# A change to a kernel

A Trainium2 kernel in raw Bass. Each change is traced through the code before it is run; then its result is given, and at the end why.

## The inputs

From the reference program:

~~~python
D_MODEL = 1024
BATCH = 1
SEQ = 256
DEPTH = 2
DEC_BATCH = 1
DEC_SEQ = 64
PAST_LEN = 128
CHUNK = 64
Q_BLOCK = 128
HEAD_DIM = 64
MIX_WIDTH = D_MODEL
H_MEM = 4
MEM_WIDTH = H_MEM * HEAD_DIM
SELF_WIDTH = MIX_WIDTH - MEM_WIDTH
H_A = SELF_WIDTH // (2 * HEAD_DIM)
H_B = SELF_WIDTH // HEAD_DIM
N_MEM = 256
N_BUCKETS = 32
REL_MAX_DIST = 128
D_FF = ((8 * D_MODEL // 3 + 127) // 128) * 128
N_A = DEPTH // 2
N_B = DEPTH - N_A
EPS = 1e-6
NEG_INF = -1e30
SCALE = HEAD_DIM ** -0.5
kernel_name = 'yoco_diff_fox_streaming_step'
~~~

The reference program's inputs, by name, type and shape:

~~~text
x_prompt: float32 [1, 256, 1024]
x_sample: float32 [1, 64, 1024]
mem_prompt: float32 [1, 256, 1024]
cache_a_k: float32 [1, 1, 128, 6, 2, 64]
cache_a_v: float32 [1, 1, 128, 6, 128]
cache_b_k: float32 [1, 128, 12, 64]
cache_b_v: float32 [1, 128, 12, 64]
cache_b_logf: float32 [1, 128, 12]
cache_mem_k: float32 [2, 1, 256, 4, 64]
cache_mem_v: float32 [2, 1, 256, 4, 64]
rel_table: float32 [32, 6]
g_ffn1: float32 [2, 1024]
w_ffn1_in: float32 [2, 1024, 5632]
w_ffn1_out: float32 [2, 2816, 1024]
g_attn: float32 [2, 1024]
g_ffn2: float32 [2, 1024]
w_ffn2_in: float32 [2, 1024, 5632]
w_ffn2_out: float32 [2, 2816, 1024]
w_out: float32 [2, 1024, 1024]
g_mem: float32 [2, 1024]
w_mkv: float32 [2, 1024, 512]
g_qm: float32 [2, 64]
g_km: float32 [2, 64]
w_in_a: float32 [1, 1024, 2560]
g_qa: float32 [1, 64]
g_ka: float32 [1, 64]
lam_q1: float32 [1, 64]
lam_k1: float32 [1, 64]
lam_q2: float32 [1, 64]
lam_k2: float32 [1, 64]
g_sub: float32 [1, 128]
w_in_b: float32 [1, 1024, 1024]
g_qb: float32 [1, 64]
g_kv: float32 [1024]
w_kv: float32 [1024, 1548]
b_f: float32 [12]
g_kb: float32 [64]
~~~

## The kernel

This version passes the check below. Parts that the changes do not touch are left out, as marked.

~~~python
import math
from contextlib import ExitStack
import concourse.bass as bass
import numpy as np
from concourse import mybir
F32 = mybir.dt.float32
F32R = mybir.dt.float32r
ALU = mybir.AluOpType
ACT = mybir.ActivationFunctionType
AX = mybir.AxisListType
P = 128
D = 1024
KD = D // P
D_FF = 2816
KF = D_FF // P
ROWS_P, ROWS_S, PAST, N_MEM = 256, 64, 128, 256
R = ROWS_P + ROWS_S
HD = 64
H_A, H_B, H_MEM = 6, 12, 4
N_BUCKETS = 32
EPS = 1e-6
SCALE = HD ** -0.5
NEG = -1e30
LAM_INIT = 0.8 - 0.6 * math.exp(-0.3 * 0)
BLK = KD * 256
BLK_OUT = (KF // 2) * P
NREL = ROWS_P + P - 1
GAIN = {n: KD * i for i, n in enumerate(
    ["mem0", "mem1", "ffn1_0", "attn_0", "ffn2_0", "kv", "ffn1_1", "attn_1", "ffn2_1"])}
HGAIN = {n: 9 * KD + i for i, n in enumerate(
    ["qa", "ka", "qm0", "qm1", "km0", "km1", "qb", "kb", "sub"])}
NGAIN = 9 * KD + 9
STAGES = [("in0", 11, 44, KD), ("mkv0", 1, 4, KD), ("mkv1", 1, 4, KD), ("out0", 8, 8, 0), ("pa", 5, 20, KD), ("wo0", 2, 8, 0),
          ("in1", 11, 44, KD), ("out1", 8, 8, 0), ("kv", 3, 12, KD),
          ("in2", 11, 44, KD), ("out2", 8, 8, 0), ("pb", 2, 8, KD), ("wo1", 2, 8, 0),
          ("in3", 11, 44, KD), ("out3", 8, 8, 0)]
PAIR0, TILE0, XN0 = {}, {}, {}
_n = _t = _x = 0
for _name, _pairs, _tiles, _xs in STAGES:
    PAIR0[_name], TILE0[_name], XN0[_name] = _n, _t, _x
    _n, _t, _x = _n + _pairs, _t + _tiles, _x + _xs
NEXT = {a[0]: b[0] for a, b in zip(STAGES, STAGES[1:])}
KIND = {"mkv": BLK, "in": BLK, "out": BLK_OUT, "pa": BLK, "pb": BLK, "wo": BLK, "kv": BLK}
def block_size(stage):
    return KIND[stage.rstrip("0123456789")]
NORM = {"in0": 0, "mkv0": 1, "pa": 2, "in1": 3, "kv": 4, "pb": 5, "in3": 6}
HNORM = {"mkv0": (0, 2, 0), "mkv1": (1, 2, 2), "pa_k": (2, 6, 4), "pa_q": (3, 6, 10), "pa_m": (4, 2, 16),
         "sub": (5, 6, 18), "kv": (6, 6, 24), "pb_m": (7, 2, 30), "pb_q": (8, 6, 32)}
IN_MS = ("pa_q", "pb_m")
HEAD_FREE = {"mkv0": 0, "mkv1": 1, "pa_k": 2, "pa_q": 2, "pa_m": 3, "sub": 5, "kv": 6, "pb_m": 7, "pb_q": 7}
AUX0 = {"mkv0": 0}
AUX0["mkv1"] = AUX0["mkv0"] + 2 + 2
AUX0["pa_k"] = AUX0["mkv1"] + 2 + 2
AUX0["pa_q"] = AUX0["pa_k"] + 6
AUX0["pa_v"] = AUX0["pa_q"] + 4
AUX0["pa_q4"] = AUX0["pa_v"] + 5
AUX0["pa_m"] = AUX0["pa_q4"] + 2
AUX0["kv"] = AUX0["pa_m"] + 2
AUX0["dec"] = AUX0["kv"] + 1 + 6 + 1 + 6
AUX0["pb_m"] = AUX0["dec"] + 2
WF = KD * HD + HD
def offsets(sizes):
    at, table = 0, {}
    for name, n in sizes:
        table[name] = (at, n)
        at += n
    return table, at
EARLY_AT, EARLY = offsets([("gain", NGAIN), ("ones_d", 1), ("eps", 1), ("ident", P)])
SELECT_AT, SELECT = offsets([("selq", 14 + P), ("selo", 15 + P), ("spread", 8 * P)])
LATE_AT, LATE = offsets([("causal", 256), ("zero", 1), ("bf", H_B), ("clf", H_B)])
CHUNKED = [(0, 0, 0, 0, 64), (1, 0, 64, 128, 128), (2, 0, 192, 256, 192), (3, 1, 0, 512, 256), (4, 1, 256, 768, 192)]
def attention_units(layer):
    heads, memory = [], []
    for t in range(6):
        if layer == 0:
            heads.append(dict(kind="diff", tile=t, q=[t] * 5, segs=CHUNKED,
                              turn=[(0, 0, 0), (128, 1, 64), (256, 2, 128), (384, 2, 256),
# ... lines 78 to 93 stand in the diff
LAST = len(START) - 1
HALF_AT = {3: 0, 4: 1}
ROW_BANK = [4, 5, 2, 3, 4, 5]
STORED = {"in1": 16 * 6, "in2": 16 * 7}
UNITS = [attention_units(0), attention_units(1)]
NU = len(UNITS[0])
EW = 1024
DEC = 832
DEC_HI = 640
def encoder_kernel(nc, a):
    ctx = ExitStack()
    with ctx:
        def sb(name, shape, dt=F32, where=ctx):
            return where.enter_context(nc.sbuf_tensor(name, shape, dt))
        def sem(name):
            return ctx.enter_context(nc.semaphore(name))
        raw = [sb(f"raw{s}", [P, BLK]) for s in range(2)]
        whi = [sb(f"whi{s}", [P, BLK], F32R) for s in range(2)]
        wlo = [sb(f"wlo{s}", [P, BLK], F32R) for s in range(2)]
        x = sb("x", [P, KD, R])
        with ExitStack() as region:
            ew12 = sb("ew12", [P, 2, EW], F32, region)
            sb("between", [P, EW], F32, region)
        xhi = sb("xhi", [P, KD, R], F32R)
        xlo = sb("xlo", [P, KD, R], F32R)
        with ExitStack() as region:
            hhi = sb("hhi", [P, KF, R], F32R, region)
            hlo = sb("hlo", [P, KF, R], F32R, region)
        with ExitStack() as region:
            wfs = sb("wfs", [P, WF], F32R, region)
        with ExitStack() as region:
            sb("below", [P, 14 * R], F32, region)
            dec = sb("dec", [P, DEC], F32R, region)
        qk = sb("qk", [P, 14, R])
        vT = sb("vT", [P, 6, R])
        mixhi = sb("mixhi", [P, KD, R], F32R)
        mixlo = sb("mixlo", [P, KD, R], F32R)
        with ExitStack() as region:
            sb("beneath", [P, 8 * R], F32, region)
            memt = sb("memt", [P, KD, N_MEM], F32, region)
        with ExitStack() as region:
            sb("under", [P, 4 * 640], F32, region)
        qz = sb("qz", [P, 8, 5, P])
        rt0, rt1, rt2 = sb("rt0", [P, R]), sb("rt1", [P, R]), sb("rt2", [P, R])
        with ExitStack() as region:
            turns = sb("turns", [P, DEC + DEC_HI], F32R, region)
        with ExitStack() as region:
            gate = sb("gate", [P, 2, R], F32, region)
            silu = sb("silu", [P, 2, R], F32, region)
            up = sb("up", [P, 2, R], F32, region)
            hid = sb("hid", [P, 2, R], F32, region)
            lz = sb("lz", [P, 3, H_B], F32, region)
            lt = sb("lt", [P, 6, 3, H_B], F32, region)
            sq = sb("sq", [P, 2, R], F32, region)
            wf = sb("wf", [P, WF], F32, region)
        pt = sb("pt", [P, 2, EW])
        ew0 = sb("ew0", [P, EW])
        dg = sb("dg", [P, 2, 5, HD])
        idd = sb("idd", [P, HD])
        hsq = sb("hsq", [P, R])
        ew = [ew0[:], ew12[:, 0], ew12[:, 1]]
        hsq_hi = sb("hsq_hi", [P, 2, R], F32R)
        hsq_lo = sb("hsq_lo", [P, 2, R], F32R)
        with ExitStack() as region:
# ... lines 158 to 180 left out
        r = sb("r", [P, R])
        rs = sb("rs", [P, R], F32R)
        early = sb("early", [P, EARLY])
        select = sb("select", [P, SELECT], F32R)
        late = sb("late", [P, LATE])
        gsub = sb("gsub", [P, 1])
        lam = sb("lam", [P, 4])
        nb = sb("nb", [P, 2, 5])
        sm = sb("sm", [P, 2, 5])
        rc = sb("rc", [P, 2, 5])
        lf = sb("lf", [P, 3, H_B])
        lf8 = sb("lf8", [P, 4, H_B])
        lf8_hi = sb("lf8_hi", [P, 3 * H_B + P], F32R)
        lf8_lo = sb("lf8_lo", [P, 3 * H_B + P], F32R)
        zT = qk[0:H_B, 13, :]
        scratch = nc.dram_tensor("bias_scratch", [64, H_A, NREL + 1], F32, kind="Internal").ap()
        banks = [ctx.enter_context(nc.psum_tensor(f"bank{i}", [P, 512], F32)) for i in range(6)]
        aux = [banks[4], banks[5]]
        OB = ctx.enter_context(nc.psum_tensor("outs", [P, 1024], F32))
        MS, HS = OB[:, 0:512], OB[:, 512:1024]
        def part(array, offsets, name):
            o, n = offsets[name]
            return array[:, o:o + n]
        ident, gain, ones_d, epsc = (part(early, EARLY_AT, n) for n in ("ident", "gain", "ones_d", "eps"))
        selq, selo, spread = (part(select, SELECT_AT, n) for n in ("selq", "selo", "spread"))
        causal, zero, bfb, clf = (part(late, LATE_AT, n) for n in ("causal", "zero", "bf", "clf"))
        def out_tile_of(t):
            return qk[:, t if t < 6 else t + 6, :]
        def tile_a(j):
            return qk[:, 6 + j, :] if j < 6 else qk[:, j - 6, :] if j < 12 else vT[:, j - 12, :] if j < 18 else qk[:, j - 6, :]
        def tile_b(j):
            return qk[:, 6 + j, :] if j < 2 else qk[:, j - 2, :]
        def pair_of(column):
            return spread[:, column * P:(column + 1) * P]
        landed = [sem(f"landed{s}") for s in range(2)]
        hi_ready = [sem(f"hi_ready{s}") for s in range(2)]
        lo_ready = [sem(f"lo_ready{s}") for s in range(2)]
        half_used = sem("half_used")
        acc_ready = sem("acc_ready")
        acc_free = sem("acc_free")
        xn_hi = sem("xn_hi")
        xn_lo = sem("xn_lo")
        sq_ready = sem("sq_ready")
        ssum_step = sem("ssum_step")
        ms_ready = sem("ms_ready")
        root = sem("root")
        r_ready = sem("r_ready")
        hsq_ready = sem("hsq_ready")
        hsq_raw = sem("hsq_raw")
        hlo_ready = sem("hlo_ready")
        hstat = sem("hstat")
        hr_ready = sem("hr_ready")
        aux_ready = sem("aux_ready")
        aux_free = sem("aux_free")
        silu_out = sem("silu_out")
        hid_ready = sem("hid_ready")
        hh_ready = sem("hh_ready")
        hl_ready = sem("hl_ready")
        s_ready = sem("s_ready")
        s_taken = sem("s_taken")
        exp_done = sem("exp_done")
        rc_ready = sem("rc_ready")
        w_ready = sem("w_ready")
        w_first = sem("w_first")
# ... lines 245 to 250 stand in the diff
        o_taken = sem("o_taken")
        mix_hi = sem("mix_hi")
        mix_lo = sem("mix_lo")
        sub_row = sem("sub_row")
        sub_scaled = sem("sub_scaled")
        sub_hi = sem("sub_hi")
        sub_lo = sem("sub_lo")
        sub_rest = sem("sub_rest")
        zeroed = sem("zeroed")
        d_turns = sem("d_turns")
        dec_hi = sem("dec_hi")
        lf_step = sem("lf_step")
        lf_act = sem("lf_act")
        lf_ready = sem("lf_ready")
        wf_hi_ready = sem("wf_hi_ready")
        wf_lo_ready = sem("wf_lo_ready")
        lam_sum = sem("lam_sum")
        lam_exp = sem("lam_exp")
        trel_ready = sem("trel_ready")
        bias_in = sem("bias_in")
        dve_chain = sem("dve_chain")
        d_mem = sem("d_mem")
        d_piece = [sem(f"d_piece{q}") for q in range(LAST)]
        d_piece1 = [sem(f"d_piece1{q}") for q in range(LAST)]
        piece1_hi = sem("piece1_hi")
        ones_there = sem("ones_there")
        d_third = sem("d_third")
        first_half = sem("first_half")
        third_hi = sem("third_hi")
        third_lo = sem("third_lo")
        piece1_lo = sem("piece1_lo")
        piece_hi = sem("piece_hi")
        wo_half = sem("wo_half")
        kv_half = sem("kv_half")
        mkv_half = sem("mkv_half")
        hs_ready = sem("hs_ready")
        hs_free = sem("hs_free")
        wo_half_lo = sem("wo_half_lo")
        piece_lo = sem("piece_lo")
        d_early = sem("d_early")
        d_x = [sem(f"d_x{q}") for q in range(LAST + 1)]
        d_const = sem("d_const")
        d_cache_a = sem("d_cache_a")
        d_cache_b = sem("d_cache_b")
        d_scratch = sem("d_scratch")
        d_bias = sem("d_bias")
        d_out = sem("d_out")
        const_loads = [(select, a["select"]), (late, a["late"]), (hot, a["hot"]), (table, a["table"]),
                       (lamv, a["lamv"])]
        CONST = 16 * len(const_loads)
        weights = {"mkv0": a["w_mkv"][0:2], "mkv1": a["w_mkv"][2:4], "pa": a["w_in_a"], "pb": a["w_in_b"],
                   "kv": a["w_kv"], "wo0": a["w_out"][0:4], "wo1": a["w_out"][4:8],
                   "in0": a["w_ffn1_in"][0:22], "in1": a["w_ffn2_in"][0:22],
                   "in2": a["w_ffn1_in"][22:44], "in3": a["w_ffn2_in"][22:44],
                   "out0": a["w_ffn1_out"][0:16], "out1": a["w_ffn2_out"][0:16],
                   "out2": a["w_ffn1_out"][16:32], "out3": a["w_ffn2_out"][16:32]}
        block = ctx.enter_context(nc.Block())
        @block.sync
        def _(sp):
            def load_pair(stage, i, n):
                size = block_size(stage)
                for s in range(2):
                    if not isinstance(n, int) or n >= 1:
                        sp.wait_ge(lo_ready[s], n)
# ... lines 315 to 396 left out
        def _(pe):
# ... lines 398 to 433 left out
            def head_broadcast(hn, f0, w, tiles=None):
                idx, s_n, _ = HNORM[hn]
# ... lines 436 to 440 left out
            def turn_slot(f, src, blocks):
                wait_aux(f)
                for v, lo, n, at in blocks:
                    last = nc.tensor.transpose(aux[f % 2][0:n, at:at + P], src[:, v, lo:lo + n], ident[:])
                last.then_inc(aux_ready, 1)
            def turn_values(f0, src, tiles, chunks):
                f = f0
                for lo, n in chunks:
                    for v0 in range(0, tiles, 4):
                        turn_slot(f, src, [(v, lo, n, (v - v0) * P) for v in range(v0, min(v0 + 4, tiles))])
# ... lines 451 to 563 left out
                            if first and q == 0:
                                def each(k, slot=slot):
                                    pe.wait_ge(hl_ready, h0 + slot * (KF // 2) + k + 1)
                            last = product(banks[q][:, 0:R], slot, 0, P,
                                           range(slot * (KF // 2), KF), KF // 2,
                                           lambda k: hhi[:, k, :], lambda k: hlo[:, k, :],
                                           slot == 0, slot == 1, each)
                            last.then_inc(acc_ready if slot else half_used, 1)
                        if after:
                            after(2 * i + q)
                body(0, True)
                if after:
                    for i in range(1, 4):
                        body(i, False)
                else:
                    with pe.Fori(1, 4) as i:
                        body(i, False)
            def attention(layer):
                units, u0 = UNITS[layer], NU * layer
                def scores(i):
                    if i >= len(units):
                        return
                    unit, u = units[i], u0 + i
                    pair = banks[2 * (i % 2):2 * (i % 2) + 2]
                    last_of = {seg[1]: n for n, seg in enumerate(unit["segs"])}
                    for n, (c, b, at, _, keys) in enumerate(unit["segs"]):
                        first = n == 0 or unit["segs"][n - 1][1] != b
                        qt, out = unit["q"][n], pair[b][:, at:at + keys]
                        stationary = qz[:, qt, c, :]
                        fox = unit["kind"] == "fox"
                        if first and i >= 2 and not fox:
                            pe.wait_ge(s_taken, 2 * (u - 2) + b + 1)
                        if fox and n == 0:
                            pe.wait_ge(s_taken, 2 * (u - 2) + 2)
                            for bank, lo, w in ((0, 0, 384), (1, 384, 448)):
                                mm(pair[bank][:, 0:w], pair_of(unit["tile"]), dec[:, lo:lo + w], start=True, stop=False)
                        t = unit["tile"]
                        if layer:
                            for h in range(2):
                                own = slice(HD * h, HD * h + HD)
                                q = qk[own, qt, 64 * c:64 * c + 64]
                                if fox:
                                    keyed = [(kbT[own, t, 0:keys], 0)] if c < 4 else [
                                        (ckT[own, t, :], 0), (kbT[own, t, ROWS_P:R], PAST)]
                                elif unit["kind"] == "mem":
                                    keyed = [(kmT[own, layer, t - 6, :], 0)]
                                else:
                                    keyed = [(cmk[own, qt - 6, :], 0)]
                                for k, to in keyed:
                                    last = mm(pair[b][own, at + to:at + to + k.shape[-1]], q, k, start=not fox,
                                              stop=not fox or last_of[b] == n and to == keyed[-1][1])
                        elif unit["kind"] == "mem":
                            last = mm(out, stationary, kmT[:, layer, t - 6, :], start=True, stop=True)
                        elif unit["kind"] == "mem_s":
                            last = mm(out, stationary, cmk[:, qt - 6, :], start=True, stop=True)
                        else:
                            k = qk[:, 6 + t, :]
                            if c < 4:
                                last = mm(out, stationary, k[:, 0:keys], start=True, stop=True)
                            else:
                                mm(out[:, 0:PAST], stationary, ckT[:, t, :], start=True, stop=True)
                                last = mm(out[:, PAST:keys], stationary, k[:, ROWS_P:R], start=True, stop=True)
                        if last_of[b] == n:
                            last.then_inc(s_ready, 1)
# ... lines 628 to 633 stand in the diff
                            if diff:
                                pe.wait_ge(w_ready, 2 * u + 1)
                            else:
                                pe.wait_ge(w_first, u - 5)
                            if layer == 0 or i >= 3:
                                pe.wait_ge(pads_clear, 3 * layer + min(i + 1 - 3 * layer, 3))
                            pe.wait_ge(aux_free, aux_by[layer][i])
# ... lines 641 to 647 stand in the diff
                                pe.wait_ge(w_second, u - 5)
                        rows = ew[u % 3][:, at:at + P]
                        if diff:
                            last = mm(aux[to // 256][:, to % 256:to % 256 + HD], rows, dg[:, u % 2, b, :],
# ... lines 652 to 663 stand in the diff
                    two = [slice(0, HD), slice(HD, P)]
                    def weights_of(lo, n, h):
                        return w[:, lo:lo + n * P].rearrange("p (c e r) -> p c e r", c=n, e=2)[:, :, h, :]
# ... lines 667 to 677 stand in the diff
                                          start=c == 0, stop=c == 1)
# ... lines 679 to 684 stand in the diff
                                          start=start, stop=stop)
                    else:
                        q = HD
                        mm(OB[:, 0:4 * q], vrow[:, 0, own], w[:, 0:4 * q], start=True, stop=False)
                        mm(OB[:, 2 * q:4 * q], vrow[:, 1, own], w[:, 4 * q:6 * q], start=False, stop=True)
                        mm(OB[:, 4 * q:5 * q], cv[:, own], w[:, 6 * q:7 * q], start=True, stop=False)
                        last = mm(OB[:, 4 * q:5 * q], vrow[:, 2, own], w[:, 7 * q:8 * q], start=False, stop=True)
                    last.then_inc(av_done, 1)
                def sub_rows(tiles):
                    for t in tiles:
                        if t == 0:
                            pe.wait_ge(hr_ready, HNORM["sub"][0] + 1)
                            pe.wait_ge(s_taken, 18)
                        if t >= 4:
                            pe.wait_ge(sub_scaled, t - 3)
                        mm(banks[ROW_BANK[t]][:, 0:R], spread[:, HD * t:HD * t + 1].broadcast_to([P, P]),
                           rs[:, 0:R], start=True, stop=True).then_inc(sub_row, 1)
                def between():
                    pe.wait_ge(pt_first, u0 + step[0] + 1)
                    pe.wait_ge(pt_second, u0 + step[0] + 1)
                step = [0]
                def run_heads_first():
                    pe.wait_ge(acc_free, TILE0["pa"] + 20)
                    scores(1)
                    for i in range(len(units)):
                        step[0] = i
                        turns_of(i)
                        scores(i + 2)
                        if i == 0:
                            between()
                            head_broadcast("pa_q", AUX0["pa_q4"] + 1, R, [5])
                        if i in (2, 3):
                            between()
                            head_broadcast("pa_m", AUX0["pa_m"] + i - 2, R, [i - 2])
                        if i == 7:
                            head_stat("sub", 5, R)
                        values(i)
                        if i == 8:
                            sub_rows(range(4))
                        if i == 0:
                            head_stat("pa_m", 0, R)
                            head_stat("pa_m", 1, R)
                        if i == 2:
                            head_stat("sub", 0, R)
                        if 2 <= i <= 5:
                            head_stat("sub", i - 1, R)
                def query_row(j):
                    pe.wait_ge(hr_ready, HNORM["pb_q"][0] + 1)
                    if j:
                        pe.wait_ge(hs_free, j)
                    mm(HS[:, 0:R], pair_of(j), rs[:, 0:R], start=True, stop=True).then_inc(hs_ready, 1)
                def run_memory_first():
                    turns_of(0)
                    pe.wait_ge(acc_free, TILE0["pb"] + 8)
                    scores(1)
                    head_stat("pb_q", 4, R)
                    head_stat("pb_q", 5, R)
                    values(0)
                    scores(2)
                    turns_of(1)
                    query_row(0)
                    values(1)
                    pe.wait_ge(hs_free, 1)
                    query_row(1)
# ... lines 749 to 833 left out
            V_CHUNKS = [(0, P), (P, P), (256, 64)]
            pe.wait_ge(ones_there, 1)
            for _ in range(15):
# ... lines 837 to 866 left out
            scores_b, attention_b, _ = attention(1)
# ... lines 868 to 906 left out
            def tail_kv(i, j):
                f = AUX0["kv"] + 1
                if i == 1 and j < 3:
                    if j == 0:
                        pe.wait_ge(acc_free, TILE0["kv"] + 12)
                    lo, n = V_CHUNKS[j]
                    turn_slot(f + 2 * j, vT, [(v, lo, n, v * P) for v in range(4)])
                    turn_slot(f + 2 * j + 1, vT, [(v, lo, n, (v - 4) * P) for v in (4, 5)])
                if i == 1 and j == 3:
                    f += 6
                    wait_aux(f)
                    for c, lo in enumerate((0, 128, 192)):
                        last = nc.tensor.transpose(aux[f % 2][:, 16 * c:16 * c + H_B], zT[:, lo:lo + P],
# ... lines 920 to 961 left out
        def _(act):
# ... lines 963 to 972 left out
            def split_half(stage, q):
                slot, half = q // 2, slice(q % 2 * BLK // 2, (q % 2 + 1) * BLK // 2)
# ... lines 975 to 977 left out
                nc.scalar.activation(whi[slot][:, half], raw[slot][:, half], ACT.Copy
# ... lines 979 to 1052 left out
                        act.wait_ge(hid_ready, m0 + 2 * i + c + 1)
                        settle()
                        nc.scalar.activation(hhi[:, bass.ds(2 * i + c, 1), :], hid[:, c:c + 1, :], ACT.Copy
                                             ).then_inc(hh_ready, 1)
                if after:
                    for i in range(4):
                        body(i, None)
                        after(i)
                with act.Fori(4 if after else 0, 10) as i:
                    body(i, None)
                body(10, block_size(NEXT[stage]))
            def ffn_out(stage, gname, xn, after=None):
                n0, t0 = PAIR0[stage], TILE0[stage]
                def body(i, size):
                    for q in range(2):
                        d = 2 * i + q
                        nsz = size if (size is not None and q == 1) else BLK_OUT
                        if nsz:
                            split_hi(0, n0 + d + 1, nsz, half_used, hu0[stage] + d + 1)
                        last = isinstance(i, int) and d == 7
                        if nsz and not last:
                            split_hi(1, n0 + d + 1, nsz, acc_ready, t0 + d + 1)
                        if xn:
                            act.wait_ge(ssum_step, KD * NORM[xn] + d - 1)
                            act.wait_ge(acc_free, t0 + d + 1)
                            settle()
                            nc.scalar.activation(xhi[:, bass.ds(d, 1), :], x[:, bass.ds(d, 1), :],
                                                 ACT.Identity, scale=gain[:, bass.ds(GAIN[gname] + d, 1)]
                                                 ).then_inc(xn_hi, 1)
                            nc.scalar.activation(sq[:, q, :], x[:, bass.ds(d, 1), :].rearrange("p o r -> p (o r)"),
                                                 ACT.Square).then_inc(sq_ready, 1)
                        if nsz and last:
                            split_hi(1, n0 + d + 1, nsz, acc_ready, t0 + d + 1)
                if after:
                    for i in range(3):
                        body(i, None)
                        after(2 * i + 1)
                else:
                    with act.Fori(0, 3) as i:
                        body(i, None)
                body(3, block_size(NEXT[stage]) if stage in NEXT else 0)
            def mix_out(stage, layer, gname, xn):
                n0, t0 = PAIR0[stage], TILE0[stage]
                for j in range(8):
                    pair, slot, col = j // 4, (j // 2) % 2, j % 2
                    if j == 0:
                        split_hi(0, n0 + 1, BLK, acc_ready, t0 + 2)
                    act.wait_ge(acc_free, t0 + j + 1)
                    input_hi(x[:, j, :], xhi[:, j, :], gname, j)
                    stream_square(NORM[xn], j, x[:, j, :], R)
                    if col == 1 and j > 1:
                        split_hi(slot, n0 + pair + 1, BLK, acc_ready, t0 + j + 1)
            def attention(layer):
                units, u0 = UNITS[layer], NU * layer
                def exps(i, bank):
                    if i >= len(units):
                        return
                    unit, u = units[i], u0 + i
                    act.wait_ge(s_taken, 2 * u + bank + 1)
                    for n, (_, b, _, at, keys) in enumerate(unit["segs"]):
                        if b == bank:
                            v = ew[u % 3][:, at:at + keys]
                            last = nc.scalar.activation(v, v, ACT.Exp, bias=nb[:, u % 2, n:n + 1], scale=-1.0,
                                                        accum_out=sm[:, u % 2, n:n + 1])
# ... lines 1117 to 1123 stand in the diff
                    nc.scalar.activation(pt[:, u % 2, 0:w], aux[0][:, 0:w], ACT.Copy).then_inc(pt_first, 1)
                def out_hi(i):
                    unit, u = units[i], u0 + i
                    t = unit["tile"]
                    act.wait_ge(o_taken, u + 1)
                    if unit["kind"] == "diff":
                        head_square("sub", t, out_tile_of(t), R)
                    elif unit["kind"] == "mem_s":
                        nc.scalar.activation(mixhi[:, 6:8, ROWS_P:R], qk[:, 12:14, ROWS_P:R], ACT.Copy
                                             ).then_inc(mix_hi, 1)
                    else:
                        w = R if unit["kind"] == "fox" else ROWS_P
                        nc.scalar.activation(mixhi[:, t, 0:w], out_tile_of(t)[:, 0:w], ACT.Copy
                                             ).then_inc(mix_hi, 1)
                def sub_tiles_hi(tiles):
                    for t in tiles:
                        act.wait_ge(sub_scaled, t + 1)
                        nc.scalar.activation(mixhi[:, t, :], out_tile_of(t), ACT.Copy).then_inc(sub_hi, 1)
                def first_exps():
                    exps(0, 0)
                    exps(0, 1)
                def out_copy(i):
                    unit, u = units[i], u0 + i
                    act.wait_ge(av_done, u + 1)
                    if unit["kind"] == "mem_s":
                        dst, o = qk[:, 12:14, ROWS_P:R], OB[:, 0:P].rearrange("p (c r) -> p c r", c=2)
                    else:
                        w = R if unit["kind"] == "fox" else ROWS_P
                        dst, o = out_tile_of(unit["tile"])[:, 0:w], OB[:, 0:w]
                    nc.scalar.activation(dst, o, ACT.Copy).then_inc(o_taken, 1)
# ... lines 1154 to 1159 stand in the diff
                    for i in range(len(units)):
                        if i < 7:
                            exps(i + 1, 1)
                        copy_first(i)
                        if i == 7:
                            exps(8, 1)
                            head_root("sub", R)
                        if 1 <= i < 7:
                            out_hi(i - 1)
                        if i == 1:
                            head_root("pa_m", R)
                        exps(i + 2, 0)
                        if i in HALF_AT:
                            split_half("wo0", HALF_AT[i])
                        if i == 8:
                            copy_rest(8)
                    out_hi(6)
                    out_hi(7)
                    split_half("wo0", 2)
                    out_hi(8)
                    sub_tiles_hi(range(6))
                    split_half("wo0", 3)
                def run_memory_first():
                    copy_first(0)
                    exps(1, 0)
                    exps(1, 1)
                    head_root("pb_q", R)
                    copy_first(1)
                    copy_rest(1)
                    out_hi(0)
                    exps(2, 0)
                    exps(2, 1)
                    out_copy(1)
                    out_hi(1)
                    exps(3, 0)
                    exps(3, 1)
                    copy_first(2)
                    copy_rest(2)
                    exps(4, 0)
                    out_copy(2)
                    out_hi(2)
                    for i in range(3, len(units)):
                        if i < 7:
                            exps(i + 1, 1)
                        if i >= 4:
                            out_copy(i - 1)
                        copy_first(i)
                        if i == 7:
                            exps(8, 1)
                        if i >= 4:
                            out_hi(i - 1)
                        if 4 <= i < 6:
                            split_half("wo1", i - 4)
                        exps(i + 2, 0)
                        if i == 7:
                            split_half("wo1", 2)
                            split_half("wo1", 3)
                    out_hi(len(units) - 1)
                return first_exps, run_memory_first if layer else run_heads_first
            hu0 = {"out0": 0, "out1": 8, "out2": 16, "out3": 24}
            act.dma_start(early[:], a["early"]).then_inc(d_early, 16)
            act.dma_start(raw[1][:, 0:256], weights["in0"][1][:, 0:256]).then_inc(d_piece1[0], 16)
            nc.scalar.preload_act_table_set("natural_log_exp_and_others")
            act.wait_ge(d_early, 16)
# ... lines 1224 to 1299 left out
            def decays_hi(j):
# ... lines 1301 to 1303 left out
                for q, (lo, w) in enumerate(((0, 384), (384, 448))):
                    f = AUX0["dec"] + q
                    act.wait_ge(aux_ready, f + 1)
                    nc.scalar.activation(dec[0:H_B, lo:lo + w], aux[f % 2][0:H_B, 0:w], ACT.Copy
# ... lines 1308 to 1315 left out
        def _(dve):
# ... lines 1317 to 1328 left out
            def split_half(stage, q):
                slot, half = q // 2, slice(q % 2 * BLK // 2, (q % 2 + 1) * BLK // 2)
# ... lines 1331 to 1335 left out
                tt(wlo[slot][:, half], raw[slot][:, half], f32(whi[slot][:, half]), ALU.subtract
# ... lines 1337 to 1345 left out
            def row_norm(stage, w):
                v, half = newton(MS[:, 0:w], P, w, (rt0, rt1, rt2))
                stt(out=r[:, 0:w], in0=v, scalar=-3.0, in1=half, op0=ALU.add, op1=ALU.mult).then_inc(r_ready, 1)
                dve.wait_ge(r_ready, NORM[stage] + 1)
            def head_root(hn, w, tmp=(rt0, rt1, rt2)):
                src = MS if hn in IN_MS else HS
                v, half = newton(src[0:64, 0:w], 64, w, tmp)
                val = tmp[0]
                stt(out=val[0:64, 0:w], in0=v, scalar=-3.0, in1=half, op0=ALU.add, op1=ALU.mult)
                link(stt(out=rs[0:64, 0:w], in0=v, scalar=-3.0, in1=half, op0=ALU.add, op1=ALU.mult))
# ... lines 1356 to 1361 left out
            def query_blocks(src, t, g, scale, used=aux_free):
                for e in range(2):
                    half = slice(HD * e, HD * e + HD)
                    last = stt(out=qz[half, t, :, HD * e:HD * e + HD],
                               in0=src[half, :].rearrange("p (c r) -> p c r", c=5), scalar=g[half, :],
                               in1=scale[half, 0:R].rearrange("p (c r) -> p c r", c=5), op0=ALU.mult, op1=ALU.mult)
# ... lines 1368 to 1371 left out
            def take_values(f0, tiles, chunks, dst):
                f = f0
                for c, (_, n) in enumerate(chunks):
# ... lines 1375 to 1385 left out
            def input_lo(src, at, k, w, lo=xlo, hi=xhi):
                stt(out=lo[:, k, 0:w], in0=src, scalar=gain[:, at:at + 1], in1=f32(hi[:, k, 0:w]),
                    op0=ALU.mult, op1=ALU.subtract).then_inc(xn_lo, 1)
            def inputs_lo(stage, gname, src, w, lo=xlo, hi=xhi, tiles=range(KD)):
                for k in tiles:
                    dve.wait_ge(xn_hi, XN0[stage] + k + 1)
                    input_lo(src(k), GAIN[gname] + k, k, w, lo, hi)
# ... lines 1393 to 1499 left out
            def attention(layer):
                units, u0 = UNITS[layer], NU * layer
                def maxima(i, bank):
# ... lines 1503 to 1505 left out
                    if bank == 0 and u >= 3:
                        dve.wait_ge(pt_ready, u - 2)
                    dve.wait_ge(s_ready, 2 * u + bank + 1)
                    for n, (c, b, at, to, keys) in enumerate(unit["segs"]):
# ... lines 1510 to 1512 left out
                        if unit["kind"] == "diff":
                            add = bias8[:, unit["tile"], low:low + keys]
                        elif unit["kind"] == "fox":
# ... lines 1516 to 1522 left out
                def invert(i, bank, scaled=False):
# ... lines 1524 to 1530 left out
                    if (unit["kind"] == "diff" or bank == 1) and not scaled:
# ... lines 1532 to 1534 left out
                    for n in own:
                        _, _, _, at, keys = unit["segs"][n]
# ... lines 1537 to 1539 left out
                def invert_both(i):
# ... lines 1541 to 1545 left out
                    for n, (_, bank, _, at, keys) in enumerate(unit["segs"]):
# ... lines 1547 to 1550 left out
                def copy_second(i):
                    unit, u = units[i], u0 + i
                    dve.wait_ge(pt_ready, u + 1)
                    if u >= 2:
                        dve.wait_ge(av_done, u - 1)
                    if unit["kind"] == "diff":
                        dst, src = pt[:, u % 2, 256:512], aux[1][:, 0:256]
                    else:
                        w = unit["turned"][1]
                        dst, src = pt[:, u % 2, 512:512 + w], aux[1][:, 0:w]
                    nc.vector.tensor_copy(dst, src).then_inc(pt_second, 1)
                def out_tile(i):
# ... lines 1563 to 1565 left out
                    if unit["kind"] == "mem_s":
                        dst, o = qk[:, 12:14, ROWS_P:R], OB[:, 0:P].rearrange("p (c r) -> p c r", c=2)
                    else:
                        w = R if unit["kind"] in ("fox", "diff") else ROWS_P
# ... lines 1570 to 1816 left out
            def decays_lo(j):
                if j != 3:
                    return
                for q, (lo, w) in enumerate(((0, 384), (384, 448))):
                    f = AUX0["dec"] + q
                    dve.wait_ge(dec_hi, q + 1)
                    tt(dec[32:32 + H_B, lo:lo + w], aux[f % 2][0:H_B, 0:w], f32(dec[0:H_B, lo:lo + w]), ALU.subtract
# ... lines 1824 to 1839 left out
        def _(pool):
# ... lines 1841 to 1866 left out
            def clear_pads(n):
                for lo in (64, 448, 960):
                    last = nc.gpsimd.memset(ew[n][:, lo:lo + 64], 0.0)
                last.then_inc(pads_clear, 1)
            def attention(layer):
                units, u0 = UNITS[layer], NU * layer
                def normalise(i):
# ... lines 1874 to 1876 left out
                    if unit["kind"] == "diff":
                        if u >= 2:
                            pool.wait_ge(pt_ready, u - 1)
# ... lines 1880 to 1891 left out
                    for n, (_, b, _, at, keys) in enumerate(unit["segs"]):
# ... lines 1893 to 1896 left out
                def out_lo(i):
                    unit, u = units[i], u0 + i
                    t = unit["tile"]
                    if unit["kind"] == "diff":
                        return
                    pool.wait_ge(mix_hi, 3 * layer + i - (6 if layer == 0 else 0) + 1)
                    if unit["kind"] == "mem_s":
                        nc.gpsimd.tensor_tensor(mixlo[:, 6:8, ROWS_P:R], qk[:, 12:14, ROWS_P:R],
                                                mixhi[:, 6:8, ROWS_P:R].bitcast(F32), ALU.subtract).then_inc(mix_lo, 1)
                    else:
                        w = R if unit["kind"] == "fox" else ROWS_P
# ... lines 1908 to 1929 left out
                def run_memory_first():
                    for i in range(len(units)):
                        if 3 <= i < 6:
                            pool.wait_ge(pt_ready, u0 + i - 2)
# ... lines 1934 to 1957 left out
            for half in range(2):
                pool.dma_start(bias8[64 * half:64 * half + 64], shifted).then_inc(d_bias, 16)
# ... lines 1960 to 1981 left out
def _t5_bucket(rel):
    half = N_BUCKETS // 2
    exact = half // 2
    n = np.abs(rel)
    nf = np.maximum(n, 1).astype(np.float32)
    large = exact + (np.log(nf / np.float32(exact)) / np.float32(math.log(128 / exact))
                     * np.float32(half - exact)).astype(np.int32)
    return np.where(rel > 0, half, 0) + np.where(n < exact, n, np.minimum(large, half - 1))
def _constants():
# ... lines 1991 to 1995 left out
    def turn(first, middle, keys):
        j, k = first + p[:, None], np.arange(keys)[None, :]
        return ((j > k).astype(f) - (j > middle).astype(f)) * (j >= 0)
    chunks = [turn(0, 64 * c + 32, 64 * c + 64) for c in range(4)] + [turn(0, 160, 192)]
    new = turn(64, 160, 192)
    new[0:64] = 0.0
    turns = np.concatenate(chunks + [turn(P, 64 * c + 32, 64 * c + 64) for c in (2, 3)] + [new], axis=1)
# ... lines 2003 to 2061 left out
def kernel(**inputs):
# ... lines 2063 to 2066 left out
    aps = {k[3:]: nc.dram_tensor(k, v.shape, F32, kind="ExternalInput").ap() for k, v in arrays.items()}
    aps.update({k: nc.dram_tensor(k, s, F32, kind="ExternalOutput").ap() for k, s in OUTPUTS.items()})
# ... lines 2069 to 2084 left out
~~~

## The check

Each version is built for the chip and then run in the instruction-level simulator with its race detector on. The run must end, and the outputs must be finite and agree with the reference within bounds. A version can fail by a data race, a semaphore race, a deadlock, NaN or inf, wrong values, a read of memory that it has not written, or a refusal by the build. The simulator fills memory that was never written with NaN and refuses most reads of bytes that still belong to an earlier tile.

## Change 1, to the kernel above

~~~diff
--- before.py
+++ after.py
@@ -78,16 +78,15 @@
                                     (512, 3, 192), (640, 3, 320), (768, 4, 384), (896, 4, 448)]))
             continue
         heads.append(dict(kind="fox", tile=t, q=[t] * 5, segs=CHUNKED,
-                          turn=[(0, 0, 0), (128, 0, 128), (256, 0, 256), (384, 1, 0),
-                                (512, 0, 384), (640, 1, 128), (768, 1, 256), (896, 1, 384)],
+                          turn=[(0, 0, 0), (128, 0, 128), (256, 0, 256), (512, 0, 384),
+                                (384, 1, 0), (640, 1, 128), (768, 1, 256), (896, 1, 384)],
                           turned=(512, 512)))
     memory.append(dict(kind="mem_s", tile=6, q=[6, 7], segs=[(4, 0, 0, 0, 256), (4, 1, 0, 512, 256)],
-                       turn=[(0, 0, 0), (128, 1, 0), (512, 0, 128), (640, 1, 128)], turned=(256, 256)))
+                       turn=[(0, 0, 0), (512, 0, 128), (128, 1, 0), (640, 1, 128)], turned=(256, 256)))
     for t in (6, 7):
         memory.append(dict(kind="mem", tile=t, q=[t] * 4,
                            segs=[(c, c // 2, 256 * (c % 2), 256 * c, 256) for c in range(4)],
-                           turn=[(0, 0, 0), (128, 1, 0), (256, 0, 128), (384, 1, 128),
-                                 (512, 0, 256), (640, 1, 256), (768, 0, 384), (896, 1, 384)],
+                           turn=[(k * 256 + b * 128, b, k * 128) for b in range(2) for k in range(4)],
                            turned=(512, 512)))
     return memory + heads if layer else heads + memory
 START = [(0, 1), (1, 2), (2, 4), (4, 6), (6, 8)]
@@ -245,6 +244,7 @@
         pads_clear = sem("pads_clear")
         w_second = sem("w_second")
         pt_ready = sem("pt_ready")
+        turned_first = sem("turned_first")
         pt_first = sem("pt_first")
         pt_second = sem("pt_second")
         av_done = sem("av_done")
@@ -628,6 +628,8 @@
                 def turns_of(i):
                     unit, u = units[i], u0 + i
                     diff = unit["kind"] == "diff"
+                    firsts = sum(b == 0 for _, b, _ in unit["turn"])
+                    seconds = 3 if unit["kind"] == "fox" else firsts // 2
                     for n, (at, b, to) in enumerate(unit["turn"]):
                         half = len(unit["turn"]) // 2
                         if n == 0:
@@ -641,7 +643,7 @@
                             if u >= 1:
                                 pe.wait_ge(pt_first, u)
                                 pe.wait_ge(pt_second, u)
-                        if n == half:
+                        if n == (half if diff else seconds):
                             if diff:
                                 pe.wait_ge(w_ready, 2 * u + 2)
                             else:
@@ -652,12 +654,15 @@
                                       start=True, stop=True)
                         else:
                             last = nc.tensor.transpose(aux[b][:, to:to + P], rows, ident[:])
+                            if n == firsts - 1:
+                                last.then_inc(turned_first, 1)
                     last.then_inc(pt_ready, 1)
                 def values(i):
                     unit, u = units[i], u0 + i
                     t, w = unit["tile"], pt[:, u % 2, :]
                     pe.wait_ge(pt_first, u + 1)
-                    pe.wait_ge(pt_second, u + 1)
+                    if unit["kind"] == "diff":
+                        pe.wait_ge(pt_second, u + 1)
                     if u >= 1:
                         pe.wait_ge(o_taken, u)
                     own = slice(t * P, (t + 1) * P)
@@ -667,11 +672,15 @@
                     if unit["kind"] == "mem_s":
                         for q in range(2):
                             for c in range(2):
+                                if c == 1 and q == 0:
+                                    pe.wait_ge(pt_second, u + 1)
                                 for h in range(2):
                                     last = mm(OB[two[h], q * HD:(q + 1) * HD], cmv[:, c, q * P + h * HD:q * P + (h + 1) * HD],
                                               weights_of(512 * c + q * P, 1, h), start=c == 0, stop=c == 1)
                     elif unit["kind"] == "mem":
                         for c in range(2):
+                            if c == 1:
+                                pe.wait_ge(pt_second, u + 1)
                             for h in range(2):
                                 at = (t - 6) * P + h * HD
                                 last = mm(OB[two[h], 0:256], vm[:, layer, c, at:at + HD], weights_of(512 * c, 4, h),
@@ -679,6 +688,8 @@
                     elif unit["kind"] == "fox":
                         for v, out, lo, n, start, stop in ((vrow[:, 0], 0, 0, 4, True, False), (vrow[:, 1], 2, 4, 2, False, True),
                                                            (cv, 4, 6, 1, True, False), (vrow[:, 2], 4, 7, 1, False, True)):
+                            if lo == 4:
+                                pe.wait_ge(pt_second, u + 1)
                             for h in range(2):
                                 at = t * P + h * HD
                                 last = mm(OB[two[h], out * HD:(out + n) * HD], v[:, at:at + HD], weights_of(lo * P, n, h),
@@ -1117,7 +1128,10 @@
                     last.then_inc(exp_done, 1)
                 def copy_first(i):
                     unit, u = units[i], u0 + i
-                    act.wait_ge(pt_ready, u + 1)
+                    if unit["kind"] == "diff":
+                        act.wait_ge(pt_ready, u + 1)
+                    else:
+                        act.wait_ge(turned_first, u - 5)
                     if u >= 2:
                         act.wait_ge(av_done, u - 1)
                     w = 256 if unit["kind"] == "diff" else unit["turned"][0]
@@ -1154,6 +1168,7 @@
                 def copy_rest(i):
                     unit, u = units[i], u0 + i
                     lo, w = 512, unit["turned"][1]
+                    act.wait_ge(pt_ready, u + 1)
                     nc.scalar.activation(pt[:, u % 2, lo:lo + w], aux[1][:, 0:w], ACT.Copy).then_inc(pt_second, 1)
                 def run_heads_first():
                     exps(1, 0)
~~~

### Trace

1. Hunks in order.
 - Unit tables: the fox, mem_s and mem `turn` lists are reordered. Entries are (column `at` in ew, aux bank b, column `to`).
 - New semaphore `turned_first`.
 - `turns_of`: `firsts` and `seconds` are computed, and the second weights wait moves from n == half to n == seconds for non-diff units. A transpose at n == firsts - 1 increments `turned_first`.
 - `values`: the `pt_second` wait stays at the top only for diff. It moves inside for mem_s, mem and fox. Touches pt, OB.
 - `copy_first` (ACT): waits `turned_first >= u - 5` for non-diff. Reads aux[0] (bank 4).
 - `copy_rest` (ACT): gains a wait on `pt_ready`. Reads aux[1] (bank 5).

2. Are the reordered lists the same sets? Fox: the same eight triples, with (512,0,384) moved before (384,1,0). mem_s: (0,0,0), (512,0,128), (128,1,0), (640,1,128), the same four. mem: `(k*256 + b*128, b, k*128)` gives, for b=0, at 0, 256, 512, 768 to 0, 128, 256, 384. For b=1 it gives 128, 384, 640, 896 to the same columns. The old list had exactly these pairs. Data placement is unchanged, and bank 0 now always comes before bank 1.

3. Can a transpose read ew above 512 before `w_second`? The old list took the second half at at=512.
 - mem: firsts=4, seconds=2, and n=2 is at=512; n=0,1 are 0 and 256.
 - mem_s: firsts=2, seconds=1, and n=1 is at=512.
 - fox: seconds=3, and n=3 is at=512; n=0..2 are 0, 128, 256. The remaining at=384 needs only `w_first` and cleared pads, both waited for at n=0.
 Every at>=512 entry stands at or after the wait. For diff, `half if diff` keeps n=4 and `w_ready >= 2u+2`.

4. Does `turned_first` count match? Units 0..5 are diff and take the other branch with no increment. Unit 6 (mem_s) gives 1, unit 7 gives 2, unit 8 gives 3. Layer 1 has u0=9 with memory units first: unit 9 gives 4, unit 12 (first fox) 7, unit 17 gives 12. ACT waits u-5: 1 at u=6, 4 at u=9, 12 at u=17. The count is exact. Only PE increments it, and the next unit's increment comes after `pt_first >= u`, so no other increment can stand in. The increment sits on n=3 or n=1 while `pt_ready` sits on the last n (7 or 3), so no instruction carries both.

5. Is aux[0] complete when ACT reads it? n == firsts-1 is the last b=0 entry of each list (step 2). The Trainium skill's TensorE page says MATMULs start and complete in program order, a transpose being one. An increment attached to that instruction therefore covers the earlier bank 0 writes. ACT copies w = 512 (256 for mem_s) columns; 4 x 128 = 512 and 2 x 128 = 256 are written.

6. Does ACT's read collide with PE still transposing? PE now writes aux[1] while ACT reads aux[0]. `aux = [banks[4], banks[5]]`, each [P, 512] F32 = 2 KiB, so one bank each. The skill's PSUM page makes a collision a matter of the same bank and quadrant, and these are different banks. The next write to aux[0] by `turns_of` waits `pt_first, u` and `pt_second, u`; this closes.

7. Does the second copy still wait for its bank? DVE `copy_second` has its own `pt_ready >= u+1`. ACT `copy_rest` formerly leaned on `copy_first`; now it has `act.wait_ge(pt_ready, u + 1)`. It runs for i=8 in layer 0 (u=8, wait 9) and for i=1, 2 in layer 1 (u=10, 11, waits 11 and 12). PE emits all transposes before `values`, so those counts arrive without needing ACT's work after this wait. The overwrite of pt[:, u%2] by `copy_rest` remains behind `av_done >= u-1` waited for in the preceding `copy_first`.

8. Does `values` read pt columns 512 and up too early?
 - mem: c=0 reads `weights_of(0, 4, h)`, columns 0..511, and c=1 starts after the wait.
 - mem_s: q=0,c=0 reads 0..127. At q=0,c=1 the wait comes first, then 512..639. q=1,c=0 reads 128..255, then 640..767, all behind both waits.
 - fox tuple order is (v, out, lo, n, start, stop). The first has lo=0, n=4: columns 0..511. The second has lo=4, where the wait is taken; lo=6 and 7 follow it.
 - diff keeps its wait at the top.
 The wait inside falls in the middle of an OB accumulation. Does another engine touch OB columns 0..511 then? Output copies wait `av_done, u + 1`, which comes on the last matmul, and `o_taken >= u` is still waited for before the first. Start and stop flags and their order are unchanged.

9. Something might have depended on the ACT wait for `pt_ready`. What lies between `turned_first` and `pt_ready` is only the bank 1 transposes: reads of ew[u%3] and writes of aux[1]. After `copy_first(i)` ACT runs `exps(i+2, 0)`, which touches ew[(u+2)%3], another buffer. It also overwrites sm[:, u%2] through accum_out. For mem_s, n=1 is both the `w_second` wait and the increment; for mem and fox the wait (n=2, n=3) is no later than n=3. So `turned_first` still implies that normalisation of unit u was signalled, as `pt_ready` did. Buffer reuse of ew by DVE waits `pt_ready, u - 2` itself, and Pool's pad clearing waits `pt_ready, u0 + i - 2`. Neither leans on ACT.

10. Other users of banks 4 and 5: `head_broadcast` at i=0, 2, 3 follows `between()`, with both pt waits, and falls in diff units. `sub_rows` (ROW_BANK 4, 5) comes after `values(8)`, which has waited `pt_second >= 9` inside its c=1 trip. Nothing printed uses aux between a unit's first transposes and its copies.

11. Deadlock? PE for unit u needs `w_second`, thus `exps(i, 1)`. ACT issues `exps(i+1, 1)` before `copy_first(i)`, so unit i's is earlier; `exps(8, 1)` follows `copy_first(7)` and precedes `copy_first(8)`. Layer 1's opening has `exps(1,1)` before `copy_first(1)` and `exps(2,1)` before `copy_first(2)`. Moving the `w_second` wait earlier in PE delays only bank 0 transposes, and `copy_first` formerly needed all of them. The `pt_second` wait moved later, and `o_taken >= u` comes from the previous unit. No new cycle appears.

12. `pt_second` has two incrementing engines. Unit u+1's copy needs `pt_ready`, which PE gives only after `pt_second >= u+1` at its n=0, so the increments are ordered as before. One more semaphore adds no memory; the printed declarations are under the 256 on the core, of which some are reserved.

13. Weighing: no fault was found. The riskiest new access is ACT's read of aux[0] while PE still transposes. It is closed by `if n == firsts - 1: last.then_inc(turned_first, 1)` together with the bank-0-first lists. The companion risk, `copy_rest` on aux[1], is closed by its added `pt_ready` wait. The forecast is that the version passes.

Verdict before the run: it passes the check (chance of passing: 93 in 100).

### Result

The version passed the check.

## Why change 1 passed

A near version failed with a data race:

~~~text
PsumBankConflict: PSUM bank conflict (core 0): Activation READ(bank4) and the earlier PE WRITE(bank4) both use PSUM bank 4, partitions 0-31, and nothing orders them: the earlier instruction is PE instruction #6547 and engine Activation is only synchronized with PE instructions through #6546.
Prior Instruction I-5409 :  PE Matmult wait:S[w_second]>=7 out=[dt.float32@bank4_set+384:[[512, 128], [1, 128]]] in=[dt.float32@early_set+83:[[211, 128], [1, 128]], dt.float32@ew0_set+512:[[1024, 128], [1, 128]]] start_tensor_calc=True stop_tensor_calc=True is_transpose=True tile_size=(128, 128) tile_position=(0, 0) 
[cut]
~~~

From that version to this one:

~~~diff
--- before.py
+++ after.py
@@ -79,6 +79,6 @@
             continue
         heads.append(dict(kind="fox", tile=t, q=[t] * 5, segs=CHUNKED,
-                          turn=[(0, 0, 0), (128, 0, 128), (256, 0, 256), (384, 1, 0),
-                                (512, 0, 384), (640, 1, 128), (768, 1, 256), (896, 1, 384)],
+                          turn=[(0, 0, 0), (128, 0, 128), (256, 0, 256), (512, 0, 384),
+                                (384, 1, 0), (640, 1, 128), (768, 1, 256), (896, 1, 384)],
                           turned=(512, 512)))
     memory.append(dict(kind="mem_s", tile=6, q=[6, 7], segs=[(4, 0, 0, 0, 256), (4, 1, 0, 512, 256)],
@@ -630,5 +630,5 @@
                     diff = unit["kind"] == "diff"
                     firsts = sum(b == 0 for _, b, _ in unit["turn"])
-                    seconds = 4 if unit["kind"] == "fox" else firsts // 2
+                    seconds = 3 if unit["kind"] == "fox" else firsts // 2
                     for n, (at, b, to) in enumerate(unit["turn"]):
                         half = len(unit["turn"]) // 2
~~~

The copy of bank 4 now starts at `turned_first`, not after all transposes. It is safe only if the instruction at `n == firsts - 1` is the last transpose into `aux[0]`. The printed lists secure this: mem_s and mem put every b = 0 entry first, and fox puts `(512, 0, 384)` at n = 3, with `firsts` = 4. By the TensorE skill page, matmuls complete in program order, so the attached increment covers all four writes.

The near version kept fox in the old order. There n = 3 was `(384, 1, 0)`, a bank 5 transpose that raised `turned_first`, and `(512, 0, 384)` followed at n = 4, where `seconds` = 4 also placed the `w_second` wait. `copy_first` reads 512 columns of bank 4, so it could overlap that write.

The message matches. Its PE instruction writes bank4+384 from ew0+512 and waits for w_second >= 7, hence u = 12, the first fox unit, with 12 % 3 = 0. Activation was synchronized only through #6546, while the write was #6547. The reordered list puts the bank 4 write before the signal, and `seconds` = 3 moves its weights wait with it. The rule, that two engines on one bank and quadrant must be ordered, comes from the PSUM skill page and the message.

On a chip. No chip run of this version is shown, and a pass in the simulator leaves that open.

The trace in hindsight. The forecast was right. Step 5 decided it, on the lists recounted in step 2; step 3 closed the companion `w_second` wait.

Step 11 is false in "delays only bank 0 transposes": no bank 0 entry gains a wait, while some bank 1 entries do. `(384, 1, 0)` in fox, `(128, 1, 0)` in mem_s, and `(128, 1, 0)` and `(384, 1, 128)` in mem stood before the old second-half wait and stand after the new one. The deadlock conclusion is unaffected.

Step 9 assigned Pool's `pt_ready` wait to pad clearing, although the lines following it are left out. Step 10 speaks only for printed aux users; part of the layer 1 PE sequence is left out. The pass settles both doubts, and the possible cycle of step 11, for the simulator only.

To carry over. When one completion signal is split so that a reader may start on the first PSUM bank early, check for every work list that the signalling index is the last write to that bank, and that operand waits tied to an index move with the reordered entry.
